# A change to a kernel

A Trainium2 kernel in Tile. Each change is traced through the code before it is run; then its result is given, and at the end why.

## The inputs

From the reference program:

~~~python
D_MODEL = 1024
BATCH = 1
SEQ = 1024
DEPTH = 1
MIX_WIDTH = D_MODEL
ATT_WIDTH = MIX_WIDTH // 2
GMLP_WIDTH = MIX_WIDTH - ATT_WIDTH
ATT_HEAD_DIM = 64
N_ATT_HEADS = ATT_WIDTH // ATT_HEAD_DIM
N_GMLP_GROUPS = 8
GMLP_GROUP_DIM = GMLP_WIDTH // N_GMLP_GROUPS
CHUNK = 128
Q_BLOCK = 128
D_FF = 2816
CONV_WIDTH = 3
EPS = 1e-6
Q_END = ATT_WIDTH
K_END = 2 * ATT_WIDTH
V_END = 3 * ATT_WIDTH
U_END = V_END + GMLP_WIDTH
G_END = U_END + GMLP_WIDTH
IN_COLS = G_END + N_ATT_HEADS
kernel_name = "fox_gmlp_convffn_hybrid"
_drawn_inputs = setup_inputs
def setup_inputs(seed: int = 0) -> dict:
    key = jax.random.key(seed)
    ks = jax.random.split(key, 16)
    f32 = jnp.float32
    x = jax.random.normal(ks[0], (BATCH, SEQ, D_MODEL), f32)
    norm_mix_g = 1.0 + 0.02 * jax.random.normal(ks[1], (DEPTH, D_MODEL), f32)
    w_in = jax.random.normal(ks[2], (DEPTH, D_MODEL, IN_COLS), f32) * D_MODEL ** -0.5
    b_forget = 2.0 + 0.5 * jax.random.normal(ks[3], (DEPTH, N_ATT_HEADS), f32)
    gmlp_norm_g = 1.0 + 0.02 * jax.random.normal(ks[4], (DEPTH, GMLP_WIDTH), f32)
    w_spatial = jax.random.normal(ks[5], (DEPTH, N_GMLP_GROUPS, CHUNK, CHUNK), f32) * CHUNK ** -0.5
    b_spatial = 1.0 + 0.1 * jax.random.normal(ks[6], (DEPTH, N_GMLP_GROUPS, CHUNK), f32)
    w_out = jax.random.normal(ks[7], (DEPTH, MIX_WIDTH, D_MODEL), f32) * MIX_WIDTH ** -0.5
    norm_ffn_g = 1.0 + 0.02 * jax.random.normal(ks[8], (DEPTH, D_MODEL), f32)
    w_up = jax.random.normal(ks[9], (DEPTH, D_MODEL, 2 * D_FF), f32) * D_MODEL ** -0.5
    conv_w = jax.random.normal(ks[10], (DEPTH, CONV_WIDTH, 2 * D_FF), f32) * CONV_WIDTH ** -0.5
    conv_b = 0.01 * jax.random.normal(ks[11], (DEPTH, 2 * D_FF), f32)
    w_down = jax.random.normal(ks[12], (DEPTH, D_FF, D_MODEL), f32) * D_FF ** -0.5
    norm_final_g = 1.0 + 0.02 * jax.random.normal(ks[13], (D_MODEL,), f32)
    return {"x": x, "norm_mix_g": norm_mix_g, "w_in": w_in, "b_forget": b_forget,
            "gmlp_norm_g": gmlp_norm_g, "w_spatial": w_spatial, "b_spatial": b_spatial,
            "w_out": w_out, "norm_ffn_g": norm_ffn_g, "w_up": w_up, "conv_w": conv_w,
            "conv_b": conv_b, "w_down": w_down, "norm_final_g": norm_final_g}
def setup_inputs(seed=0):
    import zlib
    import numpy as np
    out = dict(_drawn_inputs(seed))
    spreads = {}
    factors = {'norm_mix_g': 3.543,
     'gmlp_norm_g': 8.0,
     'norm_ffn_g': 4.552,
     'conv_b': 22.153,
     'norm_final_g': 7.537}
    for name, (base, spread) in spreads.items():
        noise = np.random.default_rng([zlib.crc32(name.encode()), seed]).standard_normal(out[name].shape)
        drawn = base * np.exp(spread * noise) if base else spread * noise
        out[name] = __import__('jax').numpy.asarray(drawn.astype(out[name].dtype))
    for name, factor in factors.items():
        out[name] = (out[name] * factor).astype(out[name].dtype)
    return out
~~~

## The kernel

This version passes the check below.

~~~python
from contextlib import ExitStack
import concourse.bass as bass
import concourse.tile as tile
from concourse import mybir
from concourse.masks import make_identity
from concourse._compat import with_exitstack
F32 = mybir.dt.float32
F32R = mybir.dt.float32r
BF16 = mybir.dt.bfloat16
AF = mybir.ActivationFunctionType
ALU = mybir.AluOpType
AX = mybir.AxisListType
P = 128
EPS = 1e-6
BIG = 3.0e38
NFF = 22
C_G1, C_G2, C_GF, C_BS, C_CW = 0, 8, 16, 24, 32
C_CB = C_CW + 44 * 3
C_N = C_CB + 44
@with_exitstack
def block_kernel(ctx: ExitStack, tc: tile.TileContext, xT, xtok, wtm, wqk, wf, cpk, bfv,
                 ggain, wsp, wout, wup, wdn, outT):
    nc = tc.nc
    act, dve, pool, pe, sp = nc.scalar, nc.vector, nc.gpsimd, nc.tensor, nc.sync
    cst = ctx.enter_context(tc.tile_pool(name="cst", bufs=1))
    sml = ctx.enter_context(tc.tile_pool(name="sml", bufs=8))
    big = ctx.enter_context(tc.tile_pool(name="big", bufs=1))
    drm = ctx.enter_context(tc.tile_pool(name="drm", bufs=1, space=bass.MemoryType.DRAM))
    psd = ctx.enter_context(tc.tile_pool(name="psd", bufs=2, space=bass.MemoryType.PSUM))
    psb = ctx.enter_context(tc.tile_pool(name="psb", bufs=4, space=bass.MemoryType.PSUM))
    uid = [0]
    def nm(s):
        uid[0] += 1
        return f"{s}_{uid[0]}"
    BUFS = {"x1": 4, "x2": 4, "t3": 1, "t2": 1, "t01": 1, "pt": 3, "V": 4, "H": 4, "G": 4, "A": 2,
            "whl": 2, "raw": 3}
    def sb(tag, shape, dt=F32):
        return big.tile(shape, dt, tag=tag, bufs=BUFS[tag], name=nm(tag))
    def bank():
        return psb.tile([P, 512], F32, tag="b", name=nm("pb"))
    def dbl():
        return psd.tile([P, 1024], F32, tag="d", name=nm("pd"))
    def f32(ap):
        return ap.bitcast(F32)
    cp = cst.tile([P, C_N], F32, name="cp")
    sp.dma_start(out=cp, in_=cpk)
    g1 = cp[:, C_G1:C_G1 + 8]
    g2 = cp[:, C_G2:C_G2 + 8]
    gf = cp[:, C_GF:C_GF + 8]
    bs = cp[:, C_BS:C_BS + 8]
    eps = cst.tile([P, 1], F32, name="eps")
    one = cst.tile([P, 1], F32, name="one")
    lim = cst.tile([P, 1], F32, name="lim")
    dve.memset(eps, EPS)
    dve.memset(one, 1.0)
    dve.memset(lim, BIG)
    ident = cst.tile([P, P], F32, name="ident")
    make_identity(nc, ident)
    identb = cst.tile([P, P], BF16, name="identb")
    dve.tensor_copy(identb, ident)
    maskb = cst.tile([P, P], BF16, name="maskb")
    pool.memset(maskb, 0.0)
    pool.affine_select(out=maskb, in_=maskb, pattern=[[-1, P]], compare_op=ALU.is_ge,
                       fill=BIG, base=0, channel_multiplier=1)
    ones = cst.tile([P, P], F32R, name="ones")
    pool.memset(f32(ones), 1.0)
    bf_sb = cst.tile([8, 1], F32, name="bf_sb")
    rstd1 = cst.tile([P, 8], F32, name="rstd1")
    ss1 = cst.tile([P, 8], F32, name="ss1")
    ncq = cst.tile([P, 8, 8], F32, name="ncq")
    qd = drm.tile([8, 2, 64, 1024], F32, name="qd")
    kd = drm.tile([8, 2, 64, 1024], F32, name="kd")
    rbd = drm.tile([8, P], F32, name="rbd")
    ncd = drm.tile([8, 1024], F32, name="ncd")
    XTAG = [("x1", "x1"), ("x1", "x1"), ("x2", "x2"), ("x2", "x2"), ("t3",), ("t2",), ("t01", "pt"), ("pt", "pt")]
    def xtile(k):
        if len(XTAG[k]) == 1:
            t = sb(XTAG[k][0], [P, 2, 1024], F32R)
            return t[:, 0, :], t[:, 1, :]
        return tuple(sb(g, [P, 1024], F32R) for g in XTAG[k])
    X = [None] * 8
    def load_x(k):
        xr = sb("raw", [P, 1024])
        X[k] = xtile(k)
        parts = [(0, 512), (512, 1024)] if k == 0 else [(0, 1024)]
        for a, b in parts:
            sp.dma_start(out=xr[:, a:b], in_=xT[k * P:(k + 1) * P, a:b])
        for a, b in parts:
            act.activation(X[k][0][:, a:b], xr[:, a:b], AF.Copy, scale=g1[:, k:k + 1])
            dve.scalar_tensor_tensor(out=X[k][1][:, a:b], in0=xr[:, a:b], scalar=g1[:, k:k + 1],
                                     in1=f32(X[k][0][:, a:b]), op0=ALU.mult, op1=ALU.subtract)
    def split_w(src, hl, hi_eng="act", lo_eng="dve"):
        h, l = hl
        if hi_eng == "act":
            act.copy(h, src)
        elif hi_eng == "pool":
            pool.tensor_copy(h, src)
        else:
            dve.tensor_copy(h, src)
        eng = dve if lo_eng == "dve" else pool
        eng.tensor_tensor(out=l, in0=src, in1=f32(h), op=ALU.subtract)
    def tm_block(bi, first, evac):
        d0, d1 = dbl(), dbl()
        banks = [bank() for _ in range(4)] + [d0[:, 0:512], d0[:, 512:1024],
                                              d1[:, 0:512], d1[:, 512:1024]]
        for kk in range(4):
            if first:
                load_x(2 * kk)
            wr = sb("raw", [P, 2, 512])
            whl = sb("whl", [P, 2, 2, 512], F32R)
            if first and kk == 0:
                for j in range(2):
                    sp.dma_start(out=wr[:, j, :], in_=wtm[bi, kk, :, j, :])
                    split_w(wr[:, j, :], (whl[:, 0, j, :], whl[:, 1, j, :]))
            else:
                sp.dma_start(out=wr, in_=wtm[bi, kk])
                split_w(wr, (whl[:, 0], whl[:, 1]))
            if first:
                load_x(2 * kk + 1)
            for j in range(2):
                k = 2 * kk + j
                for tt in range(8):
                    xs = slice(tt * P, (tt + 1) * P)
                    pe.matmul(banks[tt], X[k][0][:, xs], whl[:, 0, j, :], start=(k == 0), stop=False)
                    pe.matmul(banks[tt], X[k][0][:, xs], whl[:, 1, j, :], start=False, stop=False)
                    pe.matmul(banks[tt], X[k][1][:, xs], whl[:, 0, j, :], start=False, stop=(k == 7))
        for tt in range(8):
            evac(tt, banks[tt])
    def rstd_pass():
        for c in range(4):
            xa = sb("A", [P, 2, 1024])
            sp.dma_start(out=xa, in_=xtok[2 * c * P:(2 * c + 2) * P, :].rearrange("(j p) d -> p j d", p=P))
            for j in range(2):
                tt = 2 * c + j
                act.activation(xa[:, j, :], xa[:, j, :], AF.Square, accum_out=ss1[:, tt:tt + 1])
        act.activation(rstd1, ss1, AF.Sqrt, bias=eps[:, 0:1], scale=1.0 / 1024)
        dve.reciprocal(rstd1, rstd1)
    vgt = []
    def evac_vg(tt, ps):
        if tt % 4 == 0:
            vgt.append(sb("G", [P, 4, 512]))
        act.activation(vgt[tt // 4][:, tt % 4, :], ps, AF.Gelu_apprx_tanh, scale=rstd1[:, tt:tt + 1])
    ut = []
    def evac_u(tt, ps):
        if tt % 4 == 0:
            ut.append(sb("A", [P, 4, 512]))
        act.activation(ut[tt // 4][:, tt % 4, :], ps, AF.Gelu_apprx_tanh, scale=rstd1[:, tt:tt + 1])
    V = []
    def evac_v(tt, ps):
        if tt % 2 == 0:
            V.append(sb("V", [P, 2, 8, 2, 64], F32R))
        v = V[tt // 2]
        p3 = ps.rearrange("p (h d) -> p h d", h=8)
        act.activation(v[:, tt % 2, :, 0, :], p3, AF.Copy, scale=rstd1[:, tt:tt + 1])
        dve.scalar_tensor_tensor(out=v[:, tt % 2, :, 1, :], in0=p3, scalar=rstd1[:, tt:tt + 1],
                                 in1=f32(v[:, tt % 2, :, 0, :]), op0=ALU.mult, op1=ALU.subtract)
    pend = []
    tm_block(0, True, lambda tt, ps: pend.append((tt, ps)))
    rstd_pass()
    for tt, ps in pend:
        evac_vg(tt, ps)
    vgs = [None] * 4
    def gate_norm():
        gms = cst.tile([P, 64], F32, name="gms")
        gg = sb("raw", [P, 512])
        sp.dma_start(out=gg, in_=ggain.to_broadcast((P, 512)))
        for hf in range(2):
            sq = sb("G", [P, 4, 512])
            pool.tensor_tensor(out=sq, in0=vgt[hf], in1=vgt[hf], op=ALU.mult)
            dve.tensor_reduce(out=gms[:, hf * 32:(hf + 1) * 32],
                              in_=sq.rearrange("p t (g d) -> p (t g) d", d=64), axis=AX.X, op=ALU.add)
        act.activation(gms, gms, AF.Sqrt, bias=eps[:, 0:1], scale=1.0 / 64)
        dve.reciprocal(gms, gms)
        for c in range(4):
            vgs[c] = sb("H", [P, 2, 2, 8, 64], F32R)
        for hf in range(2):
            v3 = vgt[hf].rearrange("p t (g d) -> p (t g) d", d=64)
            dve.tensor_tensor(out=v3, in0=v3,
                              in1=gms[:, hf * 32:(hf + 1) * 32].unsqueeze(2).to_broadcast((P, 32, 64)),
                              op=ALU.mult)
            pool.tensor_tensor(out=vgt[hf], in0=vgt[hf], in1=gg.unsqueeze(1).to_broadcast((P, 4, 512)),
                               op=ALU.mult)
            for c in range(4):
                src = vgt[hf][:, :, c * P:(c + 1) * P].rearrange("p t (g d) -> p g t d", g=2)
                h = vgs[c][:, 0, :, hf * 4:hf * 4 + 4, :]
                l = vgs[c][:, 1, :, hf * 4:hf * 4 + 4, :]
                act.copy(h, src)
                dve.tensor_tensor(out=l, in0=src, in1=f32(h), op=ALU.subtract)
    gate_norm()
    tm_block(1, False, evac_u)
    rb = sb("G", [P, 1024])
    pst = bank()
    pe.transpose(pst[0:8, 0:P], rstd1, ident)
    rbt = sb("raw", [8, P])
    dve.tensor_copy(rbt, pst[0:8, 0:P])
    sp.dma_start(out=rbd, in_=rbt)
    sp.dma_start(out=rb, in_=rbd.rearrange("a b -> (a b)").unsqueeze(0).to_broadcast((P, 1024)))
    tm_block(2, False, evac_v)
    def forget():
        wf_sb = sb("raw", [P, 8, 8])
        sp.dma_start(out=wf_sb, in_=wf)
        sp.dma_start(out=bf_sb, in_=bfv)
        wf_hl = sb("raw", [P, 8, 64], F32R)
        pool.memset(f32(wf_hl), 0.0)
        dve.tensor_copy(wf_hl[:, :, 0:8], wf_sb)
        dve.tensor_tensor(out=wf_hl[:, :, 32:40], in0=wf_sb, in1=f32(wf_hl[:, :, 0:8]), op=ALU.subtract)
        z = sb("raw", [8, 1024])
        e = sb("raw", [8, 1024])
        for hf in range(2):
            ts_ = slice(hf * 512, hf * 512 + 512)
            ps = bank()
            for k in range(8):
                for s in range(2):
                    pe.matmul(ps[0:64, :], wf_hl[:, k, :], X[k][s][:, ts_], start=(k == 0 and s == 0),
                              stop=(k == 7 and s == 1))
            act.copy(z[:, ts_], ps[32:40, :])
            dve.tensor_tensor(out=z[:, ts_], in0=ps[0:8, :], in1=z[:, ts_], op=ALU.add)
        dve.tensor_tensor(out=z, in0=z, in1=rb[0:8, :], op=ALU.mult)
        dve.tensor_scalar(out=z, in0=z, scalar1=bf_sb[:, 0:1], scalar2=None, op0=ALU.add)
        dve.scalar_tensor_tensor(out=e, in0=z, scalar=-1.0, in1=z, op0=ALU.mult, op1=ALU.max)
        act.activation(e, e, AF.Exp, scale=-1.0)
        act.activation(e, e, AF.Ln, bias=one[0:8, 0:1])
        dve.tensor_scalar(out=z, in0=z, scalar1=-1.0, scalar2=0.0, op0=ALU.mult, op1=ALU.max)
        dve.tensor_tensor(out=z, in0=z, in1=e, op=ALU.add)
        dve.tensor_tensor_scan(out=e, data0=z, data1=z, initial=0.0, op0=ALU.add, op1=ALU.bypass)
        sp.dma_start(out=ncd, in_=e)
        ps = bank()
        for tt in range(8):
            pe.transpose(ps[:, tt * 8:(tt + 1) * 8], e[:, tt * P:(tt + 1) * P], ident[0:8, 0:8])
        dve.tensor_copy(ncq, ps[:, 0:64])
    forget()
    sgT = [None] * 4
    def spatial():
        wr = sb("raw", [P, 8, P])
        sp.dma_start(out=wr, in_=wsp)
        pool.affine_select(out=wr, in_=wr, pattern=[[0, 8], [1, P]], compare_op=ALU.is_ge,
                           fill=0.0, base=0, channel_multiplier=-1)
        ws = sb("whl", [P, 2, 8, P], F32R)
        split_w(wr, (ws[:, 0], ws[:, 1]))
        for g in range(8):
            c, j = g // 2, g % 2
            ps = bank()
            pe.matmul(ps, ws[:, 0, g, :], vgs[c][:, 0, j], start=True, stop=False)
            pe.matmul(ps, ws[:, 0, g, :], vgs[c][:, 1, j], start=False, stop=False)
            pe.matmul(ps, ws[:, 1, g, :], vgs[c][:, 0, j], start=False, stop=True)
            for hf in range(2):
                u3 = ut[hf][:, :, g * 64:(g + 1) * 64]
                dve.scalar_tensor_tensor(out=u3, in0=ps[:, hf * 256:(hf + 1) * 256].rearrange("p (t d) -> p t d", d=64),
                                         scalar=bs[:, g:g + 1], in1=u3, op0=ALU.add, op1=ALU.mult)
        for c in range(4):
            sgT[c] = sb("G", [P, 2, 1024], F32R)
            for hf in range(2):
                ps = bank()
                for t in range(4):
                    pe.transpose(ps[:, t * P:(t + 1) * P], ut[hf][:, t, c * P:(c + 1) * P], ident)
                o = slice(hf * 512, hf * 512 + 512)
                act.copy(sgT[c][:, 0, o], ps)
                dve.tensor_tensor(out=sgT[c][:, 1, o], in0=ps, in1=f32(sgT[c][:, 0, o]), op=ALU.subtract)
    def qk_proj(p):
        for w in range(2):
            wr = sb("raw", [P, 1024])
            sp.dma_start(out=wr, in_=wqk[2 * p + w])
            whl = sb("whl", [P, 2, 1024], F32R)
            split_w(wr, (whl[:, 0], whl[:, 1]))
            ps = dbl()
            for k in range(8):
                ks = slice(k * P, (k + 1) * P)
                for wi, xi in ((0, 0), (0, 1), (1, 0)):
                    for hf in range(2):
                        o = slice(hf * 512, hf * 512 + 512)
                        pe.matmul(ps[:, o], whl[:, wi, ks], X[k][xi][:, o], start=(k == 0 and wi == 0 and xi == 0),
                                  stop=(k == 7 and wi == 1))
            st = sb("H", [P, 2, 1024])
            dve.scalar_tensor_tensor(out=st[:, 1, :], in0=ps, scalar=(-0.125 if w == 0 else 1.0), in1=rb,
                                     op0=ALU.mult, op1=ALU.mult)
            act.copy(st[:, 0, :].bitcast(F32R), st[:, 1, :])
            pool.tensor_tensor(out=st[:, 1, :], in0=st[:, 1, :], in1=st[:, 0, :], op=ALU.subtract)
            dst = qd if w == 0 else kd
            for j in range(2):
                sp.dma_start(out=dst[2 * p + j].rearrange("s d t -> d s t"), in_=st[j * 64:(j + 1) * 64])
    qk_proj(0)
    spatial()
    for p in range(1, 4):
        qk_proj(p)
    attT = [None] * 4
    hT = [None] * 4
    TTAG = ["t01", "t01", "t2", "t3"]
    def att_head(h, order=(0, 1, 2, 3)):
        p, hh = h // 2, h % 2
        A, B = sb("x1", [P, 1024], F32R), sb("x1", [P, 1024], F32R)
        nck, B2 = sb("x2", [P, 1024]), sb("x2", [P, 1024], F32R)
        sp.dma_start(out=f32(A), in_=qd[h].rearrange("s d t -> (s d) t"))
        sp.dma_start(out=f32(B), in_=kd[h].rearrange("s d t -> (s d) t"))
        sp.dma_start(out=nck, in_=ncd[h:h + 1, :].to_broadcast((P, 1024)))
        sp.dma_start(out=f32(B2[0:64, :]), in_=kd[h, 1])
        sp.dma_start(out=f32(B2[64:128, :]), in_=kd[h, 0])
        if hh == 0:
            attT[p] = sb("A" if p < 2 else "G", [P, 2, 1024], F32R)
        po = None
        for i in order:
            w1, w2 = (2 * i + 1) * P, (2 * i + 2) * P
            tp = sb(TTAG[i], [P, w1 + w2])
            tj = (tp[:, 0:w1], tp[:, w1:w1 + w2])
            if i < 2:
                pd = dbl()
                pss = (pd[:, 0:512], pd[:, 512:1024])
            for jj in range(2):
                j = 2 * i + jj
                n = (j + 1) * P
                ps = pss[jj] if i < 2 else dbl()
                qs = slice(j * P, (j + 1) * P)
                t = tj[jj]
                pool.tensor_scalar(out=t, in0=nck[:, 0:n], scalar1=-1.0, scalar2=ncq[:, j, h:h + 1],
                                   op0=ALU.mult, op1=ALU.add)
                for c in range(0, n, 512):
                    e = min(n, c + 512)
                    last = e == n
                    pe.matmul(ps[:, c:e], A[:, qs], B[:, c:e], start=True, stop=False)
                    pe.matmul(ps[:, c:e], A[:, qs], B2[:, c:e], start=False, stop=not last)
                    if last:
                        pe.matmul(ps[:, n - P:n], identb, maskb, start=False, stop=True)
                mn = sml.tile([P, 1], F32, tag="mn", name=nm("mn"))
                rs = sml.tile([P, 1], F32, tag="rs", name=nm("rs"))
                dve.tensor_tensor_reduce(out=t, in0=ps[:, 0:n], in1=t, scale=1.0, scalar=lim[:, 0:1],
                                         op0=ALU.add, op1=ALU.min, accum_out=mn)
                act.activation(t, t, AF.Exp, bias=mn[:, 0:1], scale=-1.0, accum_out=rs)
                dve.reciprocal(rs, rs)
                pool.tensor_scalar(out=t, in0=t, scalar1=rs[:, 0:1], scalar2=1.0, op0=ALU.mult, op1=ALU.mult)
            if i % 2 == 0:
                po = bank()
            oc = (i % 2) * 256
            for k0 in range(0, 2 * i + 2, 2):
                pt = sb("pt", [P, 2, 512], F32R)
                ptr = bank()
                diag = k0 == 2 * i
                blocks = [(k0, 0, 0), (k0, 1, 128)] + ([(k0 + 1, 1, 256)] if diag else
                                                      [(k0 + 1, 0, 256), (k0 + 1, 1, 384)])
                w = 384 if diag else 512
                for k, jj, c in blocks:
                    pe.transpose(ptr[:, c:c + P], tj[jj][:, k * P:(k + 1) * P], ident)
                act.copy(pt[:, 0, 0:w], ptr[:, 0:w])
                dve.tensor_tensor(out=pt[:, 1, 0:w], in0=ptr[:, 0:w], in1=f32(pt[:, 0, 0:w]), op=ALU.subtract)
                for k in (k0, k0 + 1):
                    lhs = V[k // 2][:, k % 2, h, :, :].rearrange("p s d -> p (s d)")
                    half = k == 2 * i + 1
                    o = (k - k0) * 256
                    n = 128 if half else 256
                    oo = oc + (128 if half else 0)
                    for s in range(2):
                        pe.matmul(po[:, oo:oo + n], lhs, pt[:, s, o:o + n], start=(k == 0 and s == 0),
                                  stop=(s == 1 and half))
            if i % 2 == 1:
                hf = i // 2
                o = slice(hf * 512, hf * 512 + 512)
                r = slice(hh * 64, hh * 64 + 64)
                tm = sb("raw", [P, 512])
                act.copy(tm[r], po[64:128, :])
                dve.tensor_tensor(out=tm[r], in0=po[0:64, :], in1=tm[r], op=ALU.add)
                act.copy(attT[p][r, 0, o], tm[r])
                pool.tensor_tensor(out=attT[p][r, 1, o], in0=tm[r], in1=f32(attT[p][r, 0, o]), op=ALU.subtract)
    def sg_out(dp):
        wr = sb("raw", [P, 2, 512])
        sp.dma_start(out=wr, in_=wout[1, dp])
        whl = sb("whl", [P, 2, 2, 512], F32R)
        split_w(wr, (whl[:, 0], whl[:, 1]), "act", "pool")
        hT[dp] = sb("H", [P, 2, 1024])
        sp.dma_start(out=hT[dp], in_=xT[2 * dp * P:(2 * dp + 2) * P, :].rearrange("(j p) t -> p j t", p=P))
        for j in range(2):
            for hf in range(2):
                o = slice(hf * 512, hf * 512 + 512)
                ps = bank()
                for k in range(4):
                    ks = slice(k * P, (k + 1) * P)
                    pe.matmul(ps, whl[:, 0, j, ks], sgT[k][:, 0, o], start=(k == 0), stop=False)
                    pe.matmul(ps, whl[:, 0, j, ks], sgT[k][:, 1, o], start=False, stop=False)
                    pe.matmul(ps, whl[:, 1, j, ks], sgT[k][:, 0, o], start=False, stop=(k == 3))
                dve.tensor_tensor(out=hT[dp][:, j, o], in0=ps, in1=hT[dp][:, j, o], op=ALU.add)
    FILL = {}
    for h in range(8):
        att_head(h)
        if h == 3:
            for c in range(4):
                sg_out(c)
    xn = [None] * 8
    wo = []
    for dp in range(4):
        wr = sb("raw", [P, 2, 512])
        sp.dma_start(out=wr, in_=wout[0, dp])
        whl = sb("whl" if dp < 2 else "V", [P, 2, 2, 512], F32R)
        split_w(wr, (whl[:, 0], whl[:, 1]), "act", "pool")
        wo.append(whl)
    def row_rstd(acc, hl, rrow, n):
        act.copy(hl[0], acc)
        dve.tensor_tensor(out=hl[1], in0=acc, in1=f32(hl[0]), op=ALU.subtract)
        ps = bank()
        pe.matmul(ps[:, 0:n], ones, hl[0], start=True, stop=False)
        pe.matmul(ps[:, 0:n], ones, hl[1], start=False, stop=True)
        act.activation(rrow, ps[:, 0:n], AF.Sqrt, bias=eps[:, 0:1], scale=1.0 / 1024)
        dve.reciprocal(rrow, rrow)
    nt = sb("G", [P, 4, 512])
    nt2 = sb("G", [P, 4, 512], F32R)
    for hf in range(2):
        o = slice(hf * 512, hf * 512 + 512)
        acc = nt[:, hf, :]
        for D in range(8):
            dp, j = D // 2, D % 2
            ps = bank()
            for k in range(4):
                ks = slice(k * P, (k + 1) * P)
                pe.matmul(ps, wo[dp][:, 0, j, ks], attT[k][:, 0, o], start=(k == 0), stop=False)
                pe.matmul(ps, wo[dp][:, 0, j, ks], attT[k][:, 1, o], start=False, stop=False)
                pe.matmul(ps, wo[dp][:, 1, j, ks], attT[k][:, 0, o], start=False, stop=(k == 3))
            hv = hT[dp][:, j, o]
            dve.tensor_tensor(out=hv, in0=ps, in1=hv, op=ALU.add)
            if D == 0:
                act.activation(acc, hv, AF.Square)
            else:
                act.activation(nt[:, 2, :], hv, AF.Square)
                dve.tensor_tensor(out=acc, in0=acc, in1=nt[:, 2, :], op=ALU.add)
        rrow = nt[:, hf, :]
        row_rstd(acc, (nt2[:, 2 * hf, :], nt2[:, 2 * hf + 1, :]), rrow, 512)
        for D in range(8):
            if hf == 0:
                xn[D] = xtile(D)
            hv = hT[D // 2][:, D % 2, o]
            tmp = sb("raw", [P, 512])
            dve.scalar_tensor_tensor(out=tmp, in0=hv, scalar=g2[:, D:D + 1], in1=rrow, op0=ALU.mult, op1=ALU.mult)
            act.copy(xn[D][0][:, o], tmp)
            eng = dve if D % 2 else pool
            eng.tensor_tensor(out=xn[D][1][:, o], in0=tmp, in1=f32(xn[D][0][:, o]), op=ALU.subtract)
    acts = [None] * NFF
    wds = [None] * NFF
    def up(i):
        ca = sb("A", [P, 2, 1024])
        whls = []
        for s in range(2):
            wr = sb("raw", [P, 1024])
            sp.dma_start(out=wr, in_=wup[i, s])
            whl = sb("V", [P, 2, 1024], F32R)
            split_w(wr, (whl[:, 0], whl[:, 1]), "act", "pool")
            whls.append(whl)
        pss = [dbl(), dbl()]
        def mm(s, k, hf):
            ks = slice(k * P, (k + 1) * P)
            o = slice(hf * 512, hf * 512 + 512)
            for wi, xi in ((0, 0), (0, 1), (1, 0)):
                pe.matmul(pss[s][:, o], whls[s][:, wi, ks], xn[k][xi][:, o], start=(k == 0 and wi == 0 and xi == 0),
                          stop=(k == 7 and wi == 1))
        def conv(s):
            ps = pss[s]
            ch = s * NFF + i
            c = ca[:, s, :]
            w = [cp[:, C_CW + ch * 3 + t:C_CW + ch * 3 + t + 1] for t in range(3)]
            act.activation(c, ps, AF.Identity, bias=cp[:, C_CB + ch:C_CB + ch + 1], scale=w[2])
            dve.scalar_tensor_tensor(out=c[:, 1:1024], in0=ps[:, 0:1023], scalar=w[1], in1=c[:, 1:1024],
                                     op0=ALU.mult, op1=ALU.add)
            dve.scalar_tensor_tensor(out=c[:, 2:1024], in0=ps[:, 0:1022], scalar=w[0], in1=c[:, 2:1024],
                                     op0=ALU.mult, op1=ALU.add)
        if i == 0:
            for hf in range(2):
                for s in range(2):
                    for k in range(8):
                        mm(s, k, hf)
            conv(0)
            conv(1)
        else:
            for s in range(2):
                for k in range(8):
                    for hf in range(2):
                        mm(s, k, hf)
                conv(s)
        act.activation(ca[:, 1, :], ca[:, 1, :], AF.Silu)
        dve.tensor_tensor(out=ca[:, 0, :], in0=ca[:, 0, :], in1=ca[:, 1, :], op=ALU.mult)
        a = sb("G", [P, 2, 1024], F32R)
        acts[i] = a
        split_w(ca[:, 0, :], (a[:, 0, :], a[:, 1, :]))
        wr = sb("raw", [P, 1024])
        sp.dma_start(out=wr, in_=wdn[i * P:(i + 1) * P, :])
        whl = sb("whl", [P, 2, 1024], F32R)
        split_w(wr, (whl[:, 0], whl[:, 1]), "act", "pool")
        wds[i] = whl
    def down(i0, hfs=(0, 1), after=None):
        ffs = (i0, i0 + 1)
        order = [(D, hf) for D in range(8) for hf in hfs]
        for D, hf in order:
            o = slice(hf * 512, hf * 512 + 512)
            ds_ = slice(D * P, (D + 1) * P)
            ps = bank()
            n = 0
            for f in ffs:
                for wi, xi in ((0, 0), (0, 1), (1, 0)):
                    pe.matmul(ps, wds[f][:, wi, ds_], acts[f][:, xi, o], start=(n == 0), stop=(n == 5))
                    n += 1
            hv = hT[D // 2][:, D % 2, o]
            dve.tensor_tensor(out=hv, in0=ps, in1=hv, op=ALU.add)
            if after is not None:
                after(D, hf, hv)
    up(0)
    up(1)
    for g in range(NFF // 2):
        if g + 1 < NFF // 2:
            up(2 * g + 2)
        if g < NFF // 2 - 1:
            down(2 * g)
            up(2 * g + 3)
    nt = sb("V", [P, 4, 512])
    nt2 = sb("V", [P, 4, 512], F32R)
    for hf in range(2):
        o = slice(hf * 512, hf * 512 + 512)
        acc = nt[:, hf, :]
        def after(D, hf, hv):
            if D == 0:
                act.activation(acc, hv, AF.Square)
            else:
                act.activation(nt[:, 2, :], hv, AF.Square)
                dve.tensor_tensor(out=acc, in0=acc, in1=nt[:, 2, :], op=ALU.add)
        down(NFF - 2, (hf,), after)
        row_rstd(acc, (nt2[:, 2 * hf, :], nt2[:, 2 * hf + 1, :]), acc, 512)
        for D in range(8):
            hv = hT[D // 2][:, D % 2, o]
            dve.scalar_tensor_tensor(out=hv, in0=hv, scalar=gf[:, D:D + 1], in1=acc, op0=ALU.mult, op1=ALU.mult)
            sp.dma_start(out=outT[D * P:(D + 1) * P, o], in_=hv)
def layouts(inp):
    import numpy as np
    g = {n: np.asarray(a) for n, a in inp.items()}
    x = g["x"][0]
    w_in = g["w_in"][0]
    kp = w_in.reshape(8, P, 2568)
    tm = np.stack([kp[:, :, 2048:2560], kp[:, :, 1536:2048], kp[:, :, 1024:1536]])
    tm = tm.reshape(3, 4, 2, P, 512).transpose(0, 1, 3, 2, 4)
    qk = np.stack([kp[:, :, (b % 2) * 512 + (b // 2) * P:(b % 2) * 512 + (b // 2 + 1) * P] for b in range(8)])
    qk = qk.transpose(0, 2, 1, 3).reshape(8, P, 1024)
    wf = kp[:, :, 2560:2568].transpose(1, 0, 2)
    cw = g["conv_w"][0].reshape(3, 44, P).transpose(2, 1, 0).reshape(P, 132)
    cb = g["conv_b"][0].reshape(44, P).T
    col = lambda v: v.reshape(8, P).T
    cpk = np.concatenate([col(g["norm_mix_g"][0]), col(g["norm_ffn_g"][0]), col(g["norm_final_g"]),
                          g["b_spatial"][0].T, cw, cb], axis=1)
    wo = g["w_out"][0].reshape(2, 4, P, 4, 2, P).transpose(0, 3, 2, 4, 1, 5).reshape(2, 4, P, 2, 512)
    wu = g["w_up"][0].reshape(8, P, 2, NFF, P).transpose(3, 2, 1, 0, 4).reshape(NFF, 2, P, 1024)
    r = {"xT": x.T, "xtok": x, "wtm": tm, "wqk": qk, "wf": wf, "cpk": cpk,
         "bfv": g["b_forget"][0].reshape(8, 1), "ggain": g["gmlp_norm_g"][0].reshape(1, 512),
         "wsp": g["w_spatial"][0].transpose(2, 0, 1), "wout": wo, "wup": wu, "wdn": g["w_down"][0]}
    return {n: np.ascontiguousarray(a) for n, a in r.items()}
def kernel(**inputs):
    import numpy as np
    import concourse.bacc as bacc
    from concourse.bass_utils import run_bass_kernel_spmd
    arrays = layouts(inputs)
    nc = bacc.Bacc("TRN2", target_bir_lowering=False, num_devices=1)
    args = {n: nc.dram_tensor(n, a.shape, mybir.dt.from_np(a.dtype), kind="ExternalInput").ap()
            for n, a in arrays.items()}
    args["outT"] = nc.dram_tensor("outT", (1024, 1024), F32, kind="ExternalOutput").ap()
    with tile.TileContext(nc) as tc:
        block_kernel(tc, **args)
    r = run_bass_kernel_spmd(nc, [arrays], core_ids=[0])
    return np.ascontiguousarray(r.results[0]["outT"].T)[None]
~~~

## The check

Each version is built for the chip and then run in the instruction-level simulator with its race detector on. The run must end, and the outputs must be finite and agree with the reference within bounds. A version can fail by a data race, a semaphore race, a deadlock, NaN or inf, wrong values, a read of memory that it has not written, or a refusal by the build. The simulator fills memory that was never written with NaN and refuses most reads of bytes that still belong to an earlier tile. Tile gives a tile its slot at its first write; tiles of one tag take their slots in the order in which the code first writes them, while other ready work may be reordered; a deadlock over slots is found when the kernel is built. The race detector takes semaphore waits and drains, with what follows from them, as order. Queue order serves between TensorE's matmuls and transposes, except in the row-tile case below; on another engine it does not order a compute instruction's write after an earlier compute instruction's read, whatever the distance. It also counts as data races, when nothing orders them, two engines on one PSUM bank and 32-partition quadrant, reads included; two matmuls from different row tiles of one tiling mode into one bank and quadrant; and two Pool instructions in which different Q7 cores both read or both write the same 16 partitions, the cores being counted from each operand's start partition. A wait on an engine's compute instruction covers its earlier compute instructions. Most reads of SBUF or PSUM bytes last written under another tensor's name are refused, padding included.

## Change 1, to the kernel above

~~~diff
--- before.py
+++ after.py
@@ -23,7 +23,7 @@
     nc = tc.nc
     act, dve, pool, pe, sp = nc.scalar, nc.vector, nc.gpsimd, nc.tensor, nc.sync
     cst = ctx.enter_context(tc.tile_pool(name="cst", bufs=1))
-    sml = ctx.enter_context(tc.tile_pool(name="sml", bufs=8))
+    sml = ctx.enter_context(tc.tile_pool(name="sml", bufs=4))
     big = ctx.enter_context(tc.tile_pool(name="big", bufs=1))
     drm = ctx.enter_context(tc.tile_pool(name="drm", bufs=1, space=bass.MemoryType.DRAM))
     psd = ctx.enter_context(tc.tile_pool(name="psd", bufs=2, space=bass.MemoryType.PSUM))
@@ -32,7 +32,7 @@
     def nm(s):
         uid[0] += 1
         return f"{s}_{uid[0]}"
-    BUFS = {"x1": 4, "x2": 4, "t3": 1, "t2": 1, "t01": 1, "pt": 3, "V": 4, "H": 4, "G": 4, "A": 2,
+    BUFS = {"at": 3, "x1": 4, "x2": 4, "t3": 1, "t2": 1, "t01": 1, "pt": 3, "V": 4, "H": 4, "G": 4, "A": 2,
             "whl": 2, "raw": 3}
     def sb(tag, shape, dt=F32):
         return big.tile(shape, dt, tag=tag, bufs=BUFS[tag], name=nm(tag))
@@ -72,6 +72,7 @@
     kd = drm.tile([8, 2, 64, 1024], F32, name="kd")
     rbd = drm.tile([8, P], F32, name="rbd")
     ncd = drm.tile([8, 1024], F32, name="ncd")
+    rsd = drm.tile([8, 8, P], F32, name="rsd")
     XTAG = [("x1", "x1"), ("x1", "x1"), ("x2", "x2"), ("x2", "x2"), ("t3",), ("t2",), ("t01", "pt"), ("pt", "pt")]
     def xtile(k):
         if len(XTAG[k]) == 1:
@@ -283,6 +284,7 @@
     for p in range(1, 4):
         qk_proj(p)
     attT = [None] * 4
+    attF = [None] * 4
     hT = [None] * 4
     TTAG = ["t01", "t01", "t2", "t3"]
     def att_head(h, order=(0, 1, 2, 3)):
@@ -295,7 +297,8 @@
         sp.dma_start(out=f32(B2[0:64, :]), in_=kd[h, 1])
         sp.dma_start(out=f32(B2[64:128, :]), in_=kd[h, 0])
         if hh == 0:
-            attT[p] = sb("A" if p < 2 else "G", [P, 2, 1024], F32R)
+            attF[p] = sb("H", [P, 2, 1024])
+        rs = sml.tile([P, 8], F32, tag="rs", name=nm("rs"))
         po = None
         for i in order:
             w1, w2 = (2 * i + 1) * P, (2 * i + 2) * P
@@ -320,12 +323,9 @@
                     if last:
                         pe.matmul(ps[:, n - P:n], identb, maskb, start=False, stop=True)
                 mn = sml.tile([P, 1], F32, tag="mn", name=nm("mn"))
-                rs = sml.tile([P, 1], F32, tag="rs", name=nm("rs"))
                 dve.tensor_tensor_reduce(out=t, in0=ps[:, 0:n], in1=t, scale=1.0, scalar=lim[:, 0:1],
                                          op0=ALU.add, op1=ALU.min, accum_out=mn)
-                act.activation(t, t, AF.Exp, bias=mn[:, 0:1], scale=-1.0, accum_out=rs)
-                dve.reciprocal(rs, rs)
-                pool.tensor_scalar(out=t, in0=t, scalar1=rs[:, 0:1], scalar2=1.0, op0=ALU.mult, op1=ALU.mult)
+                act.activation(t, t, AF.Exp, bias=mn[:, 0:1], scale=-1.0, accum_out=rs[:, j:j + 1])
             if i % 2 == 0:
                 po = bank()
             oc = (i % 2) * 256
@@ -353,11 +353,21 @@
                 hf = i // 2
                 o = slice(hf * 512, hf * 512 + 512)
                 r = slice(hh * 64, hh * 64 + 64)
-                tm = sb("raw", [P, 512])
-                act.copy(tm[r], po[64:128, :])
-                dve.tensor_tensor(out=tm[r], in0=po[0:64, :], in1=tm[r], op=ALU.add)
-                act.copy(attT[p][r, 0, o], tm[r])
-                pool.tensor_tensor(out=attT[p][r, 1, o], in0=tm[r], in1=f32(attT[p][r, 0, o]), op=ALU.subtract)
+                act.copy(attF[p][r, 0, o], po[64:128, :])
+                dve.tensor_tensor(out=attF[p][r, 0, o], in0=po[0:64, :], in1=attF[p][r, 0, o], op=ALU.add)
+        ptr = bank()
+        rt = sb("raw", [8, P])
+        pe.transpose(ptr[0:8, 0:P], rs, ident)
+        dve.reciprocal(rt, ptr[0:8, 0:P])
+        sp.dma_start(out=rsd[h], in_=rt)
+        sp.dma_start(out=attF[p][hh * 64:hh * 64 + 64, 1, :],
+                     in_=rsd[h].rearrange("a b -> (a b)").unsqueeze(0).to_broadcast((64, 1024)))
+        if hh == 1:
+            attT[p] = sb("A" if p < 2 else "G", [P, 2, 1024], F32R)
+            f = attF[p]
+            pool.tensor_tensor(out=f[:, 0, :], in0=f[:, 0, :], in1=f[:, 1, :], op=ALU.mult)
+            act.copy(attT[p][:, 0, :], f[:, 0, :])
+            pool.tensor_tensor(out=attT[p][:, 1, :], in0=f[:, 0, :], in1=f32(attT[p][:, 0, :]), op=ALU.subtract)
     def sg_out(dp):
         wr = sb("raw", [P, 2, 512])
         sp.dma_start(out=wr, in_=wout[1, dp])
~~~

### Trace

1. The diff, hunk by hunk.
 - Pool `sml` goes from 8 to 4 buffers per tag.
 - `BUFS` gains `"at": 3`.
 - A DRAM tile `rsd` [8, 8, 128] is added.
 - A list `attF` is added.
 - At an even head, `att_head` now makes `attF[p]` under tag "H" ([P, 2, 1024]) where it made `attT[p]`. It also makes one `rs` [P, 8] per head.
 - The per-block reciprocal and the Pool scaling go away, and Exp accumulates into `rs[:, j:j + 1]`.
 - The head's output goes unscaled into `attF[p][r, 0, o]`.
 - A tail transposes `rs` into a bank, takes the reciprocal into a "raw" tile and stores it to `rsd[h]`. It broadcasts that back into plane 1 and, at odd heads, multiplies and splits into a late `attT[p]`.

2. Space. Tags of `big`, in KiB per partition: x1 16, x2 16, t3 8, t2 8, t01 4, pt 12, V 32, H 32, G 32, A 16, whl 16, raw 12. They sum to 204 KiB = 208896 bytes.
 `cst`, with each tile rounded up to 32 bytes: cp 832, four [.., 1] tiles 128, ident 512, identb 256, maskb 256, ones 512, rstd1 and ss1 64, ncq 256, gms 256, together 3072.
 `sml`: mn 4*32 and rs 4*32, 256 bytes. The total is 212224, against about 208 KiB = 212992. The old `sml` took 2*8*32 = 512, so this version is no larger. No call uses tag "at", so it reserves nothing. Space holds.

3. `sml` at 4 buffers. `mn` is written by the reduce and read by the Exp directly after it, so four in flight only limit overlap. `rs` lives for one head, from its first Exp to its transpose. Neither can wait on itself.

4. Is every column of `rs` written before `pe.transpose(ptr[0:8, 0:P], rs, ident)`? j = 2i + jj runs 0,1 at i = 0, 2,3 at i = 1, 4,5 at i = 2 and 6,7 at i = 3. All 8 columns are filled over 128 partitions. The transpose gives [8, 128] in one bank, fp32 in and out. `dve.reciprocal(rt, ptr[0:8, 0:P])` has one PSUM input and SBUF output, which is legal.
 Row a of `rsd[h]` holds the queries of block a, so "(a b)" is query order. That matches the columns of `po`, which are queries too.

5. Does late scaling keep the mathematics? The old code scaled each row of t, meaning each query, before P·V. The sum over keys is linear, so multiplying column t of the output by 1/rs[t] is equal. Exp takes the row minimum of the negated score as its bias, so t is at most 1 and the sum is at least 1. Overflow and division by zero are excluded.

6. Operands of the output lines. `act.copy(attF[p][r, 0, o], po[64:128, :])` reads PSUM and writes 64 SBUF partitions from 0 or 64. The add takes `po[0:64]` from PSUM and one SBUF operand, so there is only one PSUM input and never two SBUF inputs from different quadrants. The Pool multiply and subtract at odd heads read only SBUF, over all 128 partitions from 0. Plane 1 is filled by two DMAs, one per head, for rows 0:64 and 64:128. Plane 0 is filled by both heads with hf = 0 and 1. Every byte has a writer under the name `attF`.
 The DRAM round trip through `rsd[h]` is tracked as a tile dependency, so the load waits for the store's completion. The Trainium skill's page on DMA asks for exactly that wait, since two DMAs on one queue are not ordered.

7. Tag "H", 4 slots: who holds them, in code order? First come `vgs[0..3]`, read last by `spatial()`. `qk_proj(0)` runs in code order before `spatial()` and asks for `st`, so that first write would find four `vgs` tiles live. Its release needs `spatial()`, whose matmuls need `ws`, tag "whl", and banks. None of these depends on `st` of pair 0: `whl` of pair 0 is freed by its own matmuls, and the PSUM pair is held only until `st` is written, while `spatial()` takes single banks. This order stands in the passing version and is untouched, so it resolves by reordering.
 Next come the remaining `st` tiles, all freed by their stores to `qd` and `kd`.

8. Continuing on "H" with the new requests.
 - Head 0 (p = 0, hh = 0): `attF[0]` takes one slot. It is freed after head 1's tail, when `attT[0]` has been split off.
 - Head 2: `attF[1]` takes a slot, and it is freed after head 3's tail.
 - After h == 3: `sg_out(0..3)` run `hT[dp] = sb("H", [P, 2, 1024])` four times. Two slots are free at once and the other two come from `attF[0]` and `attF[1]`. All four slots now hold `hT[0..3]`.
 - Head 4 (p = 2, hh = 0): `attF[p] = sb("H", [P, 2, 1024])`, the seventh request in this run, with first write at i == 1 by `act.copy(attF[p][r, 0, o], po[64:128, :])`.

9. Can `attF[2]` get a slot? It needs one of `hT[0..3]` to be released. Each `hT` is read in the out-projection (`hv = hT[dp][:, j, o]`), in the g2 normalisation, in every `down`, and in the final `sp.dma_start(out=outT[...], in_=hv)`. The out-projection accumulates `attT[k]` for k = 0..3, and `attT[2]` is written only from `attF[2]` (`act.copy(attT[p][:, 0, :], f[:, 0, :])`). So `attF[2]` waits on the last use of an `hT`, and that use waits on `attT[2]`, which waits on `attF[2]`. The cycle is closed.

10. Could the scheduler escape by writing `attF[2]` before some `hT`? Tiles of one tag are first written in code order, and all four `hT` loads come before head 4 in the code. Even in the other order, `attF[2]` and `attF[3]` with the four `hT` would only fit by delaying `sg_out`, which the order forbids. The entry `"at": 3` would be a separate tag, but the allocation names "H".

11. Remaining tags. `attT[0]` and `attT[1]` in "A" come after the two `ut` tiles, which `spatial()` frees. `attT[2]` and `attT[3]` in "G" need `sgT` tiles, released by `sg_out`, so "G" has room. `rt` in "raw" is short-lived, and `ptr` in the bank pool is freed by the reciprocal. None of these adds a fault.

12. Weighing. Data, operands, shapes, space and arithmetic all close. The slot cycle on "H" at head 4 exists on every schedule and is met while the build allocates slots, before any simulation. The forecast is a deadlock found by the build.

Verdict before the run: it deadlocks (chance of passing: 2 in 100).

### Result

The version deadlocked.

~~~text
DeadlockException: Deadlock detected!
Tile H_372_2688 (needed by I-2757, InstTensorCopy from kernel.py::356) is waiting for a slot of tag 'H' of pool 'big' (bufs=4); all of that tag's slots are held by H_342_2432, H_349_2495, H_356_2558, H_363_2621.
Tile t2_485_3188 (needed by I-3190, InstTensorScalarPtr from kernel.py::316) is waiting for a slot of tag 't2' of pool 'big' (bufs=1); all of that tag's slots are held by t2_436_2971.
Tile t3_497_3245 (needed by I-3247, InstTensorScalarPtr from kernel.py::316) is waiting for a slot of tag 't3' of pool 'big' (bufs=1); all of that tag's slots are held by t3_448_3028.
Tile t01_477_3147 (needed by I-3149, InstTensorScalarPtr from kernel.py::316) is waiting for a slot of tag 't01' of pool 'big' (bufs=1); all of that tag's slots are held by t01_470_3119.
Tile pd_488_3199 (needed by I-3201, InstMatmult from kernel.py::321) is waiting for a slot of tag 'd' of pool 'psd' (bufs=2); all of that tag's slots are held by pd_478_3148, pd_486_3189.
Tile pb_445_3006 (needed by I-3007, InstMatmult from kernel.py::340) is waiting for a slot of tag 'b' of pool 'psb' (bufs=4); all of that tag's slots are held by pb_378_2706, pb_394_2780, pb_425_2918, pb_441_2992.
If the tiles on a line above must be live at the same time, raise bufs= for their tag or give some of them another tag.
  line 564, in kernel: with tile.TileContext(nc) as tc:
~~~

## Trying a fix

Step 9 found it: `H_372_2688` is `attF[2]`, and `H_342_2432`, `H_349_2495`, `H_356_2558` and `H_363_2621` are `hT[0..3]`. A repair can give `attF[2]` and `attF[3]` slots outside "H"; after `sg_out`, "G" has four within the present space.

~~~diff
--- before.py
+++ after.py
@@ -298,5 +298,5 @@
         sp.dma_start(out=f32(B2[64:128, :]), in_=kd[h, 0])
         if hh == 0:
-            attF[p] = sb("H", [P, 2, 1024])
+            attF[p] = sb("H" if p < 2 else "G", [P, 2, 1024])
         rs = sml.tile([P, 8], F32, tag="rs", name=nm("rs"))
         po = None
~~~

`sg_out` releases all four `sgT`, and `rb` ends with `qk_proj(3)`. "G" then takes `attF[2]`, `attT[2]`, `attF[3]` and `attT[3]`, exactly four; `nt` and `nt2` reuse the slots of the two finished `attF` tiles. "H" keeps `attF[0]`, `attF[1]` and then `hT[0..3]`. Space stays at 212224 bytes. The remaining risk is a fault in the new tail that the build never let run, yet its operands and tile dependencies look sound. Chance of passing: 90 in 100.

The patched version passed the check.

The run confirms that the deadlock is gone and that the new tail passes; the patched version was not run on a chip. The patch cures the fault for the check and keeps the whole change. It gives up spare room in "G": `nt` and `nt2` now wait for the slots of `attF[2]` and `attF[3]`, where they could follow `sgT` tiles before. Moving the `sg_out` calls after the heads would not do by itself: `attT[2]` in "G" waits for an `sgT` slot that only `sg_out` releases, and the last `hT` tiles would then wait for `attF[2]`. The unused "at" entry could go.

## Why change 1 failed

The rule comes from the check's text: a tile gets its slot at its first write, in code order within a tag, so a later request cannot overtake holders whose release depends on it. Before the change, the four `hT` were the last requests on "H", because the attention outputs sat in "A" and "G".

On a chip. The build stops while the instructions are being ordered, so no program exists and nothing reaches a chip.

The trace in hindsight. The forecast was right. Steps 8 and 9 decided it, and step 10 supplied the code-order rule that shuts the escape. The space sum of step 2 recounts: 208896 plus 3072 and 256 gives 212224. The pass of the patched version agrees with steps 4, 5 and 6, since it keeps the `rs` transpose, the late scaling and the `rsd` round trip. It agrees as well with the space in step 2 and the smaller `sml` in step 3, though no run tested any of these alone. The trace named no second fault, and the runs showed none.

To carry over. When a change puts a new short-lived tile on a tag whose slots are later filled by tiles that live to the kernel's end, list the tag's requests in code order. Check whether any new request follows the long-lived ones and feeds the work that would release them.
